# A change to a kernel

A Trainium2 kernel in Tile. Each change is traced through the code before it is run; then its result is given, and at the end why.

## The inputs

From the reference program:

~~~python
D_MODEL = 2048
BATCH = 1
SEQ = 256
DEPTH = 2
EPS = 1e-6
A_WIDTH = D_MODEL // 2
A_BLOCKS = 8
A_BLOCK = A_WIDTH // A_BLOCKS
A_CONV = 4
LRU_C = 8.0
B_WIDTH = D_MODEL // 2
B_HEAD = 64
B_HEADS = B_WIDTH // B_HEAD
B_DECAY_RANK = 64
B_AAA_RANK = 64
B_GATE_RANK = 160
B_PROJ = 3 * B_WIDTH + B_DECAY_RANK + B_AAA_RANK + B_GATE_RANK
B_SPLITS = (B_WIDTH, 2 * B_WIDTH, 3 * B_WIDTH, 3 * B_WIDTH + B_DECAY_RANK, 3 * B_WIDTH + B_DECAY_RANK + B_AAA_RANK)
B_LN_EPS = 64e-5
EVEN_IN = 2 * A_WIDTH + B_PROJ
C_WIDTH = 2 * D_MODEL
C_HEADS = 8
C_HEAD = C_WIDTH // C_HEADS
C_QKV_BLOCK = 4
C_CONV = 4
C_CHUNK = 64
D_FF = 5632
FFN_CONV = 3
N_EVEN = (DEPTH + 1) // 2
N_ODD = DEPTH // 2
kernel_name = 'hybrid_rglru_rwkv7_mlstm_convffn'
~~~

The reference program's inputs, by name, type and shape:

~~~text
x: float32 [1, 256, 2048]
even_norm: float32 [1, 2048]
even_w_in: float32 [1, 2048, 5408]
a_conv_w: float32 [1, 4, 1024]
a_conv_b: float32 [1, 1024]
a_w_r: float32 [1, 8, 128, 128]
a_b_r: float32 [1, 1024]
a_w_i: float32 [1, 8, 128, 128]
a_b_i: float32 [1, 1024]
a_lambda: float32 [1, 1024]
b_mu: float32 [1, 3360]
b_w0: float32 [1, 1024]
b_w_up: float32 [1, 64, 1024]
b_a0: float32 [1, 1024]
b_a_up: float32 [1, 64, 1024]
b_g_up: float32 [1, 160, 1024]
b_k_k: float32 [1, 1024]
b_k_a: float32 [1, 1024]
b_r_k: float32 [1, 16, 64]
b_ln_w: float32 [1, 1024]
b_ln_b: float32 [1, 1024]
even_w_out: float32 [1, 2048, 2048]
odd_norm: float32 [1, 2048]
odd_w_in: float32 [1, 2048, 8192]
c_conv_w: float32 [1, 4, 4096]
c_conv_b: float32 [1, 4096]
c_w_q: float32 [1, 1024, 4, 4]
c_w_k: float32 [1, 1024, 4, 4]
c_w_v: float32 [1, 1024, 4, 4]
c_w_if: float32 [1, 3, 4096, 16]
c_b_if: float32 [1, 16]
c_ln_w: float32 [1, 4096]
c_skip: float32 [1, 4096]
odd_w_out: float32 [1, 4096, 2048]
ffn_norm: float32 [2, 2048]
ffn_w_gate: float32 [2, 2048, 5632]
ffn_w_up: float32 [2, 2048, 5632]
ffn_conv_w: float32 [2, 3, 5632]
ffn_conv_b: float32 [2, 5632]
ffn_w_down: float32 [2, 5632, 2048]
final_norm: float32 [2048]
~~~

## The kernel

This version passes the check below. Parts that the changes do not touch are left out, as marked.

~~~python
import math
from contextlib import ExitStack
from itertools import chain
import numpy as np
import concourse.bass as bass
import concourse.tile as tile
from concourse import mybir
from concourse._compat import with_exitstack
F32 = mybir.dt.float32
F32R = mybir.dt.float32r
AF = mybir.ActivationFunctionType
ALU = mybir.AluOpType
AX = mybir.AxisListType
PSUM = bass.MemoryType.PSUM
P = 128
T = 256
D = 2048
KD = D // P
DFF = 5632
NF = DFF // P
AW = 1024
CW = 4096
NH = 16
CHUNK = 64
NCK = T // CHUNK
EPS = 1e-6
LN_EPS_B = 64e-5
LRU_C = 8.0
DEC = math.exp(-0.5)
CHEADS = 8
CTILES = 4
TICK = 4
WAITS = [2, 6, 1, 0, 2, 6, 12, 1, 1, 0, 1, 1, 1, 7]
ZSTEP = 7
EWIDE = False
PIECES = 4
SW = [4, 2]
OWAITS = [5, 2, 4]
AWAITS = [0, 4, 0, 1, 1, 3]
def wait(n):
    for _ in range(n):
        yield
_VEC = [("even_norm", KD), ("odd_norm", KD), ("ffn_norm0", KD), ("ffn_norm1", KD), ("final_norm", KD),
# ... lines 44 to 47 left out
VOFF = {}
NV = 0
# ... lines 50 to 52 left out
_CON = {"con": [("ident", P), ("ones", P)],
        "con_even": [("hones", P), ("gmask", P), ("m16T", 64), ("moffT", 64), ("bm", 4), ("id16", T), ("scan", T)],
        "con_odd": [("dmask", 384), ("bdmask", P), ("zero", 32)]}
COFF = {}
NC = {}
# ... lines 58 to 62 left out
def _constants():
    c = {g: np.zeros((P, n), np.float32) for g, n in NC.items()}
    p = np.arange(P)[:, None]
    def put(name, a):
        g, o, n = COFF[name]
        c[g][:, o:o + n] = a
# ... lines 69 to 78 left out
    put("id16", np.tile(np.eye(16).reshape(1, T), (P, 1)))
# ... lines 80 to 84 left out
class Builder:
    def __init__(self, tc, io, ctx):
        self.tc, self.nc, self.io = tc, tc.nc, io
        self.tile_pool = lambda **k: tc.tile_pool(reuse_waits="tile", **k)
        nc = self.nc
        self.n = 0
        pool = lambda name, bufs, **k: ctx.enter_context(self.tile_pool(name=name, bufs=bufs, **k))
# ... lines 92 to 96 left out
        self.vec_sb = self.const.tile([P, NV], F32, name="vec_sb")
# ... lines 98 to 104 left out
    def load_x(self, gain, low, outs):
        nc = self.nc
        res = self.act.tile([P, KD, T], F32, name="res")
# ... lines 108 to 123 left out
    def load_vec(self, gain):
        g = VOFF[gain]
        for lo, hi in ((0, g), (g + KD, NV)):
            if hi > lo:
                self.nc.sync.dma_start(out=self.vec_sb[:, lo:hi], in_=self.io["vec"][:, lo:hi])
    def vec(self, name, i=0, n=1):
        return self.vec_sb[:, VOFF[name] + i:VOFF[name] + i + n]
    def con(self, name):
        g, o, n = COFF[name]
        return self.cons[g][:, o:o + n]
    def load_con(self, group, pool, queue=None):
        self.cons[group] = pool.tile([P, NC[group]], F32, name=f"{group}_sb")
        (queue or self.nc.gpsimd).dma_start(out=self.cons[group], in_=self.io[group])
    def name(self, s):
        self.n += 1
        return f"{s}_{self.n}"
    def split(self, src, x):
        self.nc.scalar.copy(x[:, 1], src)
        self.nc.vector.tensor_tensor(out=x[:, 0], in0=src, in1=x[:, 1].bitcast(F32), op=ALU.subtract)
    def start(self, gen):
        self.tasks.append(gen)
        return gen
    def tick(self):
        for g in list(self.tasks):
            if next(g, self) is self:
                self.tasks.remove(g)
    def finish(self, *gens):
        while any(g in self.tasks for g in gens):
            self.tick()
    def chunk(self, src, n=2048, pieces=PIECES):
        nc = self.nc
        raw = self.raw.tile([P, n], F32, name=self.name("raw"), tag="raw")
        nc.sync.dma_start(out=raw, in_=src)
        hi = self.parts.tile([P, n], F32R, name=self.name("wh"), tag="wh")
        lo = self.parts.tile([P, n], F32R, name=self.name("wl"), tag="wl")
        w = n // pieces
        for i in range(pieces):
            s = slice(i * w, i * w + w)
            nc.scalar.copy(hi[:, s], raw[:, s])
            nc.vector.tensor_tensor(out=lo[:, s], in0=raw[:, s], in1=hi[:, s].bitcast(F32), op=ALU.subtract)
        return hi, lo
    def mm3(self, ps, w, c, x, start, stop):
        TE = self.nc.tensor
# ... lines 167 to 177 left out
    def psum_mm(self):
        return self.mm_ps.tile([P, 2, T], F32, name=self.name("mm"), tag="mm")
    def project(self, src, wide=True):
        w = self.chunk(src)
        ps = self.psum_mm()
        ps = ps if wide else ps[:, 0]
        for k in range(KD):
            self.mm3(ps, w, slice(k * P, k * P + P), self.x[k], k == 0, k == KD - 1)
            if k % TICK == TICK - 1:
                self.tick()
        return ps
    def projections(self, src, n, wide=True):
        ahead = [self.project(src[i], wide) for i in range(2)]
        yield from ahead
        for i in range(2, n):
            yield self.project(src[i], wide)
    def flat(self, src, nk, nm, x, done):
        w, ps = None, None
# ... lines 196 to 207 left out
    def mm3_pair(self, ps, w, c, x, start, stop):
        TE = self.nc.tensor
        hi = [w[0][:, i:i + P] for i in c]
        lo = [w[1][:, i:i + P] for i in c]
        for i in range(2):
            TE.matmul(ps[:, i], hi[i], x, start=start, stop=False)
        for i in range(2):
            TE.matmul(ps[:, i, 1], lo[i], x[:, 1], start=False, stop=stop)
    def flat_pairs(self, src, nk, npair, x, pool):
        w, ps = None, None
        for i in range(npair * nk):
# ... lines 219 to 221 left out
            if k == 0:
                ps = pool.tile([P, 2, 2, T], F32, name=self.name("mp"), tag="mp")
# ... lines 224 to 229 left out
    def norm_tile(self, k, gain):
        if gain is not None:
            self.operand(k, gain)
        self.square(k)
        if gain is None:
            self.nc.scalar.activation(self.res[k], self.res[k], AF.Copy, scale=self.vec("final_norm", k))
    def operand(self, k, gain):
        nc, a = self.nc, self.act
        x, g = self.res[k], self.vec(gain, k)
        self.x[k] = xk = a.tile([P, 2, T], F32R, name=self.name("x"), tag=f"x{k}")
        nc.scalar.activation(xk[:, 1], x, AF.Copy, scale=g)
        nc.vector.scalar_tensor_tensor(out=xk[:, 0], in0=x, scalar=g, in1=xk[:, 1].bitcast(F32),
                                       op0=ALU.mult, op1=ALU.subtract)
    def square(self, k, engine=None):
        nc, a = self.nc, self.act
        x = self.res[k]
        if k == 0:
            self.sumsq = a.tile([P, T], F32, name=self.name("ssq"), tag="ssq")
        sq = a.tile([P, T], F32, name=self.name("sq"), tag="sq", bufs=2) if k else self.sumsq
        if engine:
            engine.tensor_tensor(out=sq, in0=x, in1=x, op=ALU.mult)
        else:
            nc.scalar.activation(sq, x, AF.Square)
        if k:
            (engine or nc.vector).tensor_tensor(out=self.sumsq, in0=self.sumsq, in1=sq, op=ALU.add)
    def norm_end(self):
        self.rstd = None
        self.start(self.rstd_steps())
    def rstd_steps(self):
        nc, a = self.nc, self.act
        yield from wait(SW[0])
        ps = self.norm_psum()
        for i in range(2):
            nc.tensor.matmul(ps[:, i:i + 1], self.sumsq[:, i * P:i * P + P], self.con("ones")[:, 0:1],
                             start=True, stop=True)
        ms = a.tile([P, 2], F32, name=self.name("ms"), tag="ms")
        nc.vector.tensor_scalar(ms, ps[:, 0:2], 1.0 / D, EPS, op0=ALU.mult, op1=ALU.add)
        r = self.rsqrt(a, ms, 2)
        yield from wait(SW[1])
        self.rstd = self.row_bcast(self.norm_psum, a, r, "rstd")
    def rsqrt(self, pool, x, n):
        nc = self.nc
        r = pool.tile([P, n], F32, name=self.name("rsq"), tag=f"rsq{n}")
        nc.gpsimd.tensor_tensor(out=r, in0=x, in1=self.minus_half(n), op=ALU.pow)
        return r
    def minus_half(self, n):
        if not hasattr(self, "mh"):
            self.mh = self.const.tile([P, 8], F32, name="minus_half")
            self.nc.gpsimd.memset(self.mh, -0.5)
        return self.mh[:, 0:n]
    def row_bcast(self, psum, pool, cols, tag):
        nc = self.nc
        ps = psum()
        for i in range(2):
            dg = pool.tile([P, P], F32, name=self.name("dg"), tag="diag", bufs=2)
            nc.vector.tensor_scalar(dg, self.con("ident"), cols[:, i:i + 1], None, op0=ALU.mult)
            nc.tensor.matmul(ps[:, i * P:i * P + P], self.con("ones"), dg, start=True, stop=True)
        out = pool.tile([P, T], F32, name=self.name("bc"), tag=tag)
        nc.scalar.copy(out, ps[:, 0:T])
        return out
    def conv(self, pool, xp, ntap, wname, stride, bname, i, tag, bufs=None):
        nc = self.nc
        o = pool.tile([P, T], F32, name=self.name(tag), tag=tag, bufs=bufs)
        nc.scalar.activation(o, xp[:, ntap - 1:ntap - 1 + T], AF.Identity,
                             bias=self.vec(bname, i), scale=self.vec(wname, (ntap - 1) * stride + i))
        for j in range(ntap - 1):
            nc.vector.scalar_tensor_tensor(out=o, in0=xp[:, j:j + T], scalar=self.vec(wname, j * stride + i), in1=o,
                                           op0=ALU.mult, op1=ALU.add)
        return o
    def scaled(self, pool, ps, pad, tag, bufs=None):
        nc = self.nc
        while self.rstd is None:
            self.tick()
        n = ps.shape[0]
        o = pool.tile([P, T + 3 if pad else T], F32, name=self.name(tag), tag=tag, bufs=bufs)[0:n, 0:pad + T]
        if pad:
            nc.gpsimd.memset(o[:, 0:pad], 0.0)
        r = o[:, pad:]
        if len(ps.shape) == 3:
            nc.scalar.copy(r, ps[:, 0])
            nc.vector.tensor_tensor(out=r, in0=ps[:, 1], in1=r, op=ALU.add)
            ps = r
        nc.vector.tensor_tensor(out=r, in0=ps, in1=self.rstd[0:n], op=ALU.mult)
        return o
    def add_residual(self, m, ps, gain):
        for i in range(2):
            self.nc.vector.tensor_tensor(out=self.res[m], in0=ps[:, i], in1=self.res[m], op=ALU.add)
        if gain is not False:
            self.norm_tile(m, gain)
    def ffn(self, l, gain):
        nc, tc = self.nc, self.tc
        with ExitStack() as es:
            big = es.enter_context(self.tile_pool(name=f"ffn{l}", bufs=1))
            tmp = es.enter_context(self.tile_pool(name=f"ffnt{l}", bufs=2))
            nps = es.enter_context(self.tile_pool(name=f"ffn_ps{l}", bufs=1, space=PSUM))
            pps = es.enter_context(self.tile_pool(name=f"ffn_pp{l}", bufs=2, space=PSUM))
            self.norm_psum = lambda: nps.tile([P, T], F32, name=self.name("np"), tag="np")
# ... lines 327 to 329 left out
            for f, ps in enumerate(chain(ahead, pairs)):
# ... lines 331 to 335 left out
                ux.append(big.tile([P, 2, T], F32R, name=self.name("ux"), tag=f"u{f}"))
# ... lines 337 to 340 left out
    def even(self, gain):
        nc, tc = self.nc, self.tc
        with ExitStack() as es:
            E = self.E = es.enter_context(self.tile_pool(name="even", bufs=1))
            self.W = es.enter_context(self.tile_pool(name="evt", bufs=2))
            self.PW = es.enter_context(self.tile_pool(name="ev_ps", bufs=3, space=PSUM))
            self.PC = es.enter_context(self.tile_pool(name="ev_ps2", bufs=2, space=PSUM))
            y = [E.tile([P, 2, T], F32, name=f"y{i}", tag=f"y{i}") for i in range(8)]
            y = [t[:, i] for t in y for i in range(2)]
            self.one_mu = E.tile([P, 27], F32, name="one_minus_mu")
            ein = self.io["ein"]
            self.norm_psum = lambda: self.pw(P, T)
            low = [(self.pc(P, T), P), (self.pc(P, T), P), (self.pw(P, T), 32)]
            self.load_x("even_norm", self.io["elow"], low)
            self.load_vec("even_norm")
# ... lines 356 to 358 left out
            nc.vector.tensor_scalar(self.one_mu, self.vec("mu", 0, 27), -1.0, 1.0, op0=ALU.mult, op1=ALU.add)
            xwa, *xg = [self.shifted(self.W, p[0:n], i, "t1") for i, (p, n) in enumerate(low)]
            nc.scalar.activation(xwa[0:64], xwa[0:64], AF.Tanh)
            for t in xg:
                self.sigmoid(t, t)
            lowr = [E.tile([P, T], F32R, name=f"lowr{i}") for i in (0, 1, 4)]
            g2 = E.tile([P, 2, T], F32R, name="lowr_g")
            for r, x in zip(lowr, (xwa[0:64], xwa[64:P], xg[1])):
                n = x.shape[0]
                nc.scalar.copy(r[0:n], x)
                nc.vector.tensor_tensor(out=r[n:2 * n], in0=x, in1=r[0:n].bitcast(F32), op=ALU.subtract)
            nc.scalar.copy(lowr[2][64:96], lowr[2][0:32].bitcast(F32))
            self.split(xg[0], g2)
            lowr[2:2] = [g2[:, 1], g2[:, 0]]
            half = E.tile([P, 4, 8], F32, name="half")
            for i, b in enumerate(("w0", "a0", "a_b_r", "a_b_i")):
                nc.vector.tensor_scalar(half[:, i], self.vec(b, 0, 8), 0.5, None, op0=ALU.mult)
            self.half = half
            ps = chain([ahead], ps)
            pairs, lru = [], []
            for j in range(8):
                lw = self.wt("lora", P, 2, P, bufs=1)
                (nc.gpsimd if j else nc.sync).dma_start(out=lw, in_=self.io["lora"][j, :, 0:2])
                lru_w = self.wt("lru_w", P, 2, P, bufs=1)
                nc.gpsimd.dma_start(out=lru_w, in_=self.io["a_w"][j])
                k, r, v = (self.shifted(self.W, next(ps), 3 + 3 * j + i, t)
                           for i, t in enumerate("krv"))
                if j == 0:
                    rate = self.lru_rate()
                if j > 2:
                    self.finish(pairs[j - 3])
                pairs.append(self.start(self.rwkv_pair(j, lw, lowr, r, k, v, y[8 + j])))
                xa = self.scaled(self.W, next(ps), 3, "xa")
                ga = self.scaled(self.W, next(ps), 0, "ga")
                lru.append(self.start(self.rg_lru(j, lru_w, xa, ga, rate, y[j])))
            self.finish(*lru)
            yx = [None] * 16
            def parts(i):
                pool, tag = (E, f"y{i - 8}") if 8 <= i < 15 else (self.act, f"x{i}")
                yx[i] = pool.tile([P, 2, T], F32R, name=self.name("yx"), tag=tag)
                self.split(y[i], yx[i])
            for i in range(8):
                parts(i)
            self.flat(self.io["eoa"], 8, KD, yx[:8], lambda m, ps: self.add_residual(m, ps, False))
            self.finish(*pairs)
            for i in range(8, 16):
                parts(i)
            self.flat(self.io["eob"], 8, KD, yx[8:], lambda m, ps: self.add_residual(m, ps, gain))
    def shifted(self, pool, ps, i, tag):
        nc = self.nc
        n = ps.shape[0]
        p = self.scaled(self.W, ps, 1, "pn")
        o = pool.tile([n, T], F32, name=self.name(tag), tag=tag)
        nc.scalar.activation(o, p[:, 1:1 + T], AF.Copy, scale=self.one_mu[0:n, i:i + 1])
        nc.vector.scalar_tensor_tensor(out=o, in0=p[:, 0:T], scalar=self.vec("mu", i)[0:n], in1=o,
                                       op0=ALU.mult, op1=ALU.add)
        return o
    def pw(self, *shape):
        return self.PW.tile(list(shape), F32, name=self.name("pw"), tag="pw")
    def pc(self, *shape):
        return self.PC.tile(list(shape), F32, name=self.name("pc"), tag="pc")
    def wt(self, tag, *shape, bufs=None):
        return self.W.tile(list(shape) or [P, T], F32, name=self.name(tag), tag=tag, bufs=bufs)
    def sigmoid(self, out, x, bias=0.0):
        self.nc.scalar.activation(out, x, AF.Tanh, bias=bias, scale=0.5)
        self.nc.scalar.activation(out, out, AF.Copy, bias=0.5, scale=0.5)
    def rwkv_pair(self, j, lw, low, r, k, v, out):
        nc = self.nc
        V, A, TE = nc.vector, nc.scalar, nc.tensor
        idn = self.con("ident")
        H = (slice(0, 64), slice(64, P))
        hp = (0, 1)
        keep = lambda tag, *shape: self.wt(tag, *shape, bufs=2)
        once = lambda tag, *shape: self.wt(tag, *shape, bufs=1)
        c3 = lambda x: x.rearrange("p (c t) -> p c t", c=NCK)
        p1, p2 = self.pw(P, T), self.pw(P, T)
        hi = self.W.tile([P, 2, P], F32R, name=self.name("lh"), tag="lh", bufs=1)
        lo = self.W.tile([64, 2, P], F32R, name=self.name("ll"), tag="ll", bufs=1)
        A.copy(hi, lw)
        nc.gpsimd.tensor_tensor(out=lo, in0=lw[0:64], in1=hi[0:64].bitcast(F32), op=ALU.subtract)
        for i, p in enumerate((p1, p2)):
            TE.matmul(p, hi[:, i], low[i], start=True, stop=False)
            TE.matmul(p, lo[:, i], low[i][0:64], start=False, stop=True)
        sw, a = self.wt("t0"), once("a")
        self.sigmoid(sw, p1, self.half[:, 0, j:j + 1])
        self.sigmoid(a, p2, self.half[:, 1, j:j + 1])
        cum = self.wt("t1")
        V.tensor_tensor_scan(out=cum, data0=self.con("scan"), data1=sw, initial=0.0, op0=ALU.mult, op1=ALU.add)
        ep = once("ep", P, NCK, CHUNK + 1)
        nc.gpsimd.memset(ep[:, :, 0:1], 1.0)
        A.activation(ep[:, :, 1:], c3(cum), AF.Exp, scale=-DEC)
        epi = once("epi")
        A.activation(epi, cum, AF.Exp, scale=DEC)
        pc = keep("pc", P, NCK)
        V.tensor_copy(out=pc, in_=ep[:, :, CHUNK])
        kk = once("kk")
        A.activation(kk, k, AF.Copy, scale=self.vec("k_k", j))
        sq = self.wt("t0")
        A.activation(sq, kk, AF.Square)
        yield from wait(WAITS[0])
        ps = self.pw(P, T)
        TE.matmul(ps, self.con("hones"), sq, start=True, stop=True)
        rs = self.wt("t1")
        V.tensor_scalar(rs, ps, 1e-12, None, op0=ALU.max)
        A.activation(rs, rs, AF.Ln)
        A.activation(rs, rs, AF.Exp, scale=-0.5)
        V.tensor_tensor(out=kk, in0=kk, in1=rs, op=ALU.mult)
        t = self.wt("t0")
        V.scalar_tensor_tensor(out=t, in0=a, scalar=-1.0, in1=k, op0=ALU.add, op1=ALU.mult)
        V.scalar_tensor_tensor(out=k, in0=t, scalar=self.vec("k_a", j), in1=k, op0=ALU.mult, op1=ALU.add)
        ar = keep("ar", P, NCK, 2, CHUNK)
        bk = once("bk", P, NCK, 3, CHUNK)
        V.scalar_tensor_tensor(out=ar[:, :, 0], in0=c3(kk), scalar=-1.0, in1=ep[:, :, 0:CHUNK], op0=ALU.mult, op1=ALU.mult)
        V.tensor_tensor(out=ar[:, :, 1], in0=c3(r), in1=ep[:, :, 1:], op=ALU.mult)
        V.tensor_tensor(out=kk, in0=kk, in1=a, op=ALU.mult)
        V.tensor_tensor(out=bk[:, :, 0], in0=c3(kk), in1=c3(epi), op=ALU.mult)
        V.tensor_tensor(out=bk[:, :, 1], in0=c3(k), in1=c3(epi), op=ALU.mult)
        A.copy(bk[:, :, 2], bk[:, :, 0])
        t = self.wt("t1")
        V.scalar_tensor_tensor(out=t, in0=r, scalar=self.vec("r_k", j), in1=k, op0=ALU.mult, op1=ALU.mult)
        yield from wait(WAITS[1])
        ps = self.pw(P, T)
        TE.matmul(ps, self.con("hones"), t, start=True, stop=True)
        bonus = keep("bonus")
        V.tensor_tensor(out=bonus, in0=ps, in1=v, op=ALU.mult)
        uv = keep("uv", P, NCK, 2, CHUNK)
        ps = self.pw(P, NCK // 2, P)
        for c in range(NCK // 2):
            TE.transpose(ps[:, c], v[:, c * P:c * P + P], idn)
        for o in hp:
            V.tensor_copy(out=uv[0:64, o::2, 1], in_=ps[H[o], :, 64:P])
            A.copy(uv[64:P, o::2, 0], ps[H[o], :, 0:64])
        yield from wait(WAITS[2])
        bt = keep("bt", P, 2, NCK - 1, CHUNK)
        for h in hp:
            ps = self.pw(P, NCK - 1, P)
            for c in range(NCK - 1):
                TE.transpose(ps[:, c], bk[:, c, h:h + 2].rearrange("p a b -> p (a b)"), idn)
            A.copy(bt[:, h], ps[:, :, H[h]])
        z = lambda tag, bufs=1: self.wt(tag, P, NCK, CHUNK, bufs=bufs)
        bc = lambda x: x.unsqueeze(1).to_broadcast([x.shape[0], NCK, CHUNK])
        dt, ot, gk, gr = z("zd"), z("zo", 2), z("gk"), []
        m = {n: self.con(n) for n in ("m16T", "moffT", "gmask")}
        for h in hp:
            yield from wait(WAITS[3])
            ps = self.pw(P, NCK, P)
            for c in range(NCK):
                TE.matmul(ps[:, c], bk[H[h], c, h:h + 2], ar[H[h], c], start=True, stop=True)
            u, w = H[h], H[1 - h]
            V.tensor_tensor(out=dt[u], in0=ps[u, :, 0:CHUNK], in1=bc(m["m16T"][u]), op=ALU.mult)
            V.tensor_tensor(out=ot[u], in0=ps[u, :, 0:CHUNK], in1=bc(m["moffT"][u]), op=ALU.mult)
            V.tensor_tensor(out=gk[w], in0=ps[w, :, 0:CHUNK], in1=bc(m["gmask"][w, 0:CHUNK]), op=ALU.mult)
            gr.append(keep(f"gr{h}", P, NCK, CHUNK))
            V.tensor_tensor(out=gr[h], in0=ps[:, :, CHUNK:], in1=bc(m["gmask"][:, CHUNK:]), op=ALU.mult)
        dc, DT = self.wt("dc", P, NCK, 16), once("blocks", 32, 16, 16)
        V.tensor_reduce(out=dc, in_=dt.rearrange("p c (b j) -> p c j b", j=16), axis=AX.X, op=ALU.add)
        for c in range(NCK):
            nc.gpsimd.dma_start(out=DT[8 * c:8 * c + 8], in_=dc[:, c])
        def prod(lt, x):
            ps = self.pw(P, NCK, CHUNK)
            for c in range(NCK):
                for h in hp:
                    TE.matmul(ps[H[h], c], lt[H[h], c], x[H[h], c], start=True, stop=True)
            return ps
        yield from wait(WAITS[4])
        ps = self.pw(P, NCK, CHUNK)
        for c in range(NCK):
            for h in hp:
                TE.matmul(ps[H[h], c], gk[H[1 - h], c], uv[H[1 - h], c, h], start=True, stop=True)
        mv = z("mv", 2)
        A.copy(mv, ps)
        zz, tmp = once("zz", 32, 16, 2, 16), once("ztmp", 32, T)
        Z = zz[:, :, 0]
        yield from wait(WAITS[5])
        V.tensor_tensor(out=Z, in0=DT.rearrange("p j i -> p i j"), in1=self.con("id16")[0:32].rearrange("p (i j) -> p i j", j=16), op=ALU.add)
        for k in range(1, 15):
            w = [32, 15 - k, k]
            t = tmp[:, 0:w[1] * k].rearrange("p (i j) -> p i j", j=k)
            V.tensor_tensor(out=t, in0=DT[:, k, k + 1:].unsqueeze(2).to_broadcast(w), in1=Z[:, k:k + 1, 0:k].to_broadcast(w),
                            op=ALU.mult)
            V.tensor_tensor(out=Z[:, k + 1:, 0:k], in0=t, in1=Z[:, k + 1:, 0:k], op=ALU.add)
            if k % ZSTEP == 0:
                yield
        V.tensor_copy(out=zz[:, :, 1], in_=Z.rearrange("p i j -> p j i"))
        zc = self.wt("zc", P, NCK, 2, 16)
        for c in range(NCK):
            nc.gpsimd.dma_start(out=zc[:, c].rearrange("p a j -> p (a j)"), in_=zz[8 * c:8 * c + 8])
        yield from wait(WAITS[6])
        zf = once("zf", P, NCK, 2, CHUNK)
        V.tensor_tensor(out=zf.rearrange("p c a (b j) -> p (c a) b j", j=16),
                        in0=zc.rearrange("p c a j -> p (c a) j").unsqueeze(2).to_broadcast([P, 2 * NCK, 4, 16]),
                        in1=self.con("bm").unsqueeze(1).unsqueeze(3).to_broadcast([P, 2 * NCK, 4, 16]), op=ALU.mult)
        e, zt = z("ze"), zf[:, :, 1]
        A.copy(e, prod(ot, zf[:, :, 0]))
        yield from wait(WAITS[7])
        tt = zt
        for n in range(3):
            ps = prod(e, tt)
            tt = z("tt", 2) if n == 2 else z("tq")
            V.tensor_tensor(out=tt, in0=ps, in1=zt, op=ALU.add)
            yield from wait(WAITS[8])
        gw = once("gate", P, 2, P)
        nc.gpsimd.dma_start(out=gw, in_=self.io["lora"][j, :, 2:])
        y = once("y", P, 2, 2, CHUNK)
        s = None
        for c in range(NCK):
            x = mv[:, c]
            if s is not None:
                x = self.wt(f"x{j % 2}", P, CHUNK)
                ps = self.pc(P, CHUNK)
                for h in hp:
                    TE.matmul(ps[H[h]], ar[H[h], c, 0], s[H[h], h], start=True, stop=True)
                V.tensor_tensor(out=x, in0=ps, in1=mv[:, c], op=ALU.add)
                yield from wait(WAITS[10])
            ps = self.pc(P, CHUNK)
            for h in hp:
                TE.matmul(ps[H[h]], tt[H[h], c], x[H[h]], start=True, stop=True)
            V.tensor_copy(out=uv[H[0], c, 0], in_=ps[H[0]])
            V.tensor_copy(out=uv[H[1], c, 1], in_=ps[H[1]])
            yield from wait(WAITS[11])
            if c < NCK - 1:
                ps = self.pc(P, CHUNK)
                for h in hp:
                    TE.matmul(ps[H[h]], bt[:, h, c], uv[:, c, h], start=True, stop=True)
                sn = self.wt(f"s{j % 2}", P, 2, CHUNK)
                nc.gpsimd.memset(sn, 0.0)
                for h in hp:
                    p1 = pc[H[h], c:c + 1]
                    if s is None:
                        V.tensor_scalar(sn[H[h], h], ps[H[h]], p1, None, op0=ALU.mult)
                    else:
                        if h == 0:
                            sd = once("sd", P, 2, CHUNK)
                            A.activation(sd, s, AF.Copy, scale=pc[:, c:c + 1])
                        V.scalar_tensor_tensor(out=sn[H[h], h], in0=ps[H[h]], scalar=p1, in1=sd[H[h], h],
                                               op0=ALU.mult, op1=ALU.add)
            yp = self.pc(P, 2, CHUNK)
            R = H[c % 2]
            if s is not None:
                TE.matmul(yp[R], ar[:, c, 1], s, start=True, stop=False)
            for h in hp:
                TE.matmul(yp[R, h], gr[h][:, c], uv[:, c, h], start=s is None, stop=s is None or h == 1)
            A.copy(y[R, c // 2], yp[R])
            yield from wait(WAITS[12])
            if c < NCK - 1:
                s = sn
        gh = self.W.tile([P, 2, P], F32R, name=self.name("gh"), tag="gh", bufs=1)
        gl = self.W.tile([P, P], F32R, name=self.name("gl"), tag="gl", bufs=1)
        A.copy(gh, gw)
        nc.gpsimd.tensor_tensor(out=gl, in0=gw[:, 0], in1=gh[:, 0].bitcast(F32), op=ALU.subtract)
        nc.gpsimd.tensor_tensor(out=gh[64:96, 1], in0=gw[64:96, 1], in1=gh[64:96, 1].bitcast(F32), op=ALU.subtract)
        y3 = y.rearrange("p c h v -> p (c h) v")
        st = self.wt("st", P, 4)
        V.tensor_reduce(out=st, in_=y3, axis=AX.X, op=ALU.add)
        V.tensor_scalar(st, st, 1.0 / 64, None, op0=ALU.mult)
        V.tensor_tensor(out=y3, in0=y3, in1=st.unsqueeze(2).to_broadcast([P, 4, 64]), op=ALU.subtract)
        sq = self.wt("lnsq", P, 4, 64)
        A.activation(sq, y3, AF.Square)
        var = self.wt("var", P, 4)
        V.tensor_reduce(out=var, in_=sq, axis=AX.X, op=ALU.add)
        V.tensor_scalar(var, var, 1.0 / 64, LN_EPS_B, op0=ALU.mult, op1=ALU.add)
        rs = self.rsqrt(self.W, var, 4)
        V.tensor_tensor(out=y3, in0=y3, in1=rs.unsqueeze(2).to_broadcast([P, 4, 64]), op=ALU.mult)
        yield from wait(WAITS[13])
        ps = self.pc(P, T)
        for c in range(2):
            TE.transpose(ps[:, c * P:c * P + P], y[:, c].rearrange("p h v -> p (h v)"), idn)
        A.activation(out, ps, AF.Identity, bias=self.vec("ln_b", j), scale=self.vec("ln_w", j))
        V.tensor_tensor(out=out, in0=out, in1=bonus, op=ALU.add)
        ps = self.pc(P, T)
        TE.matmul(ps, gh[:, 0], low[3], start=True, stop=False)
        TE.matmul(ps, gh[:, 0], low[2], start=False, stop=False)
        TE.matmul(ps, gl, low[2], start=False, stop=False)
        TE.matmul(ps, gh[0:96, 1], low[4][0:96], start=False, stop=True)
        V.tensor_tensor(out=out, in0=ps, in1=out, op=ALU.mult)
    def lru_rate(self):
        nc, E = self.nc, self.E
        V = nc.vector
        lam = self.vec("a_lambda", 0, 8)
        t = lambda n: E.tile([P, 8], F32, name=n)
        e, z, z2, s, neg = t("lr_e"), t("lr_z"), t("lr_z2"), t("lr_s"), t("lr_n")
        nc.scalar.activation(e, lam, AF.Abs)
        nc.scalar.activation(e, e, AF.Exp, scale=-1.0)
        V.tensor_scalar(z, e, 2.0, None, op0=ALU.add)
        V.reciprocal(out=z, in_=z)
        V.tensor_tensor(out=z, in0=z, in1=e, op=ALU.mult)
        V.tensor_tensor(out=z2, in0=z, in1=z, op=ALU.mult)
# ... lines 646 to 649 left out
        V.tensor_tensor(out=s, in0=s, in1=z, op=ALU.mult)
        V.tensor_scalar(neg, lam, -1.0, 0.0, op0=ALU.mult, op1=ALU.max)
        p4 = t("lr_p")
        V.scalar_tensor_tensor(out=p4, in0=s, scalar=2.0, in1=neg, op0=ALU.mult, op1=ALU.add)
# ... lines 654 to 657 left out
    def rg_lru(self, i, w, xa, ga, rate, out):
        nc = self.nc
        V, A = nc.vector, nc.scalar
# ... lines 661 to 664 left out
        for n in range(2):
            ps = self.pw(P, T)
            nc.tensor.matmul(ps, w[:, n], x, start=True, stop=True)
            s = self.wt(("lru_r", "lru_i")[n], bufs=1)
            A.activation(s, ps, AF.Tanh, bias=self.half[:, 2 + n, i:i + 1], scale=0.5)
            gates.append(s)
        r, ig = gates
        a, th, a2 = self.wt("lru_a", bufs=1), self.wt("lru_t", bufs=1), self.wt("t1")
        A.activation(a, r, AF.Exp, scale=n4, bias=n4)
        A.activation(th, r, AF.Tanh, scale=p4, bias=p4)
        A.activation(a2, a, AF.Square)
        V.scalar_tensor_tensor(out=th, in0=a2, scalar=1.0, in1=th, op0=ALU.add, op1=ALU.mult)
        A.activation(th, th, AF.Sqrt)
        V.scalar_tensor_tensor(out=ig, in0=ig, scalar=1.0, in1=x, op0=ALU.add, op1=ALU.mult)
        V.scalar_tensor_tensor(out=ig, in0=ig, scalar=0.5, in1=th, op0=ALU.mult, op1=ALU.mult)
        V.tensor_tensor_scan(out=out, data0=a, data1=ig, initial=0.0, op0=ALU.mult, op1=ALU.add)
        g = self.wt("t0")
        A.activation(g, ga, AF.Square)
        A.activation(g, g, AF.Copy, bias=1.0, scale=0.044715)
        V.tensor_tensor(out=g, in0=g, in1=ga, op=ALU.mult)
        A.activation(g, g, AF.Tanh, scale=(2.0 / math.pi) ** 0.5)
        V.scalar_tensor_tensor(out=ga, in0=g, scalar=1.0, in1=ga, op0=ALU.add, op1=ALU.mult)
        V.scalar_tensor_tensor(out=out, in0=ga, scalar=0.5, in1=out, op0=ALU.mult, op1=ALU.mult)
    def odd(self, gain, folded, fold_pool):
        nc, tc = self.nc, self.tc
        V, A, TE = nc.vector, nc.scalar, nc.tensor
        io = self.io
        with ExitStack() as es:
            big = es.enter_context(self.tile_pool(name="odd", bufs=1))
            big_tile = lambda dt, n: big.tile([P, CTILES, T], dt, name=self.name(n), tag="big", bufs=17)
            self.load_con("con_odd", big)
            raws, xcs, vs = [], [], []
            gates = big.tile([P, 2, 16], F32, name="gates")
            with ExitStack() as e1:
                sml = e1.enter_context(self.tile_pool(name="odd1", bufs=2))
                psr = e1.enter_context(self.tile_pool(name="odd1_ps", bufs=2, space=PSUM))
                psa = e1.enter_context(self.tile_pool(name="odd1_acc", bufs=1, space=PSUM))
                wl, wv, fa, fv = folded
                bdm = self.con("bdmask").rearrange("p (g j) -> p g j", j=4)
                four = lambda w: w.unsqueeze(1).to_broadcast([P, 32, 4])
                nc.gpsimd.memset(gates, 0.0)
                ops = (four, bdm, wl, wv, fa, fv)
                self.norm_psum = lambda: psr.tile([P, T], F32, name=self.name("np"), tag="pr")
                ps = self.projections(io["oin"], CHEADS * CTILES)
                for h in range(CHEADS):
                    xc4, v4 = big_tile(F32, "xc"), big_tile(F32, "v")
                    vt = v4.rearrange("p a b -> p (a b)").rearrange("p (s c) -> p s c", s=2)
                    raw = big.tile([P, 384], F32, name=self.name("raw"), tag="sc", bufs=CHEADS)
# ... lines 713 to 722 left out
            with ExitStack() as e2:
                sml = e2.enter_context(self.tile_pool(name="odd2", bufs=2))
                one = e2.enter_context(self.tile_pool(name="odd2c", bufs=1))
                psw = e2.enter_context(self.tile_pool(name="odd2_ps", bufs=3, space=PSUM))
                pss = e2.enter_context(self.tile_pool(name="odd2_ps2", bufs=2, space=PSUM))
                pw = lambda *s: psw.tile(list(s), F32, name=self.name("pz"), tag="pz")
                pst = lambda *s: pss.tile(list(s), F32, name=self.name("pt"), tag="pt")
                zs = {}
                nums = self.start(self.heads_out(one, sml, pw, pst, gates, raws, vs, xcs, zs, big_tile, yx))
                for ct in range(CHEADS * CTILES):
                    while len(zs) >= 6:
# ... lines 734 to 739 left out
    def head_tile(self, h, q, xm, xc, vt, raw, gates, st, ops, sml, psr, psa):
        nc = self.nc
        V, A, TE = nc.vector, nc.scalar, nc.tensor
# ... lines 743 to 746 left out
        bl = sml.tile([P, P], F32, name=self.name("bl"), tag="bl")
        V.tensor_tensor(out=bl.rearrange("p (g j) -> p g j", j=4), in0=four(wl[:, ct]), in1=bdm, op=ALU.mult)
        bv = sml.tile([P, P + 17], F32, name=self.name("bv"), tag="bv")
        V.tensor_tensor(out=bv[:, 0:P].rearrange("p (g j) -> p g j", j=4), in0=four(wv[:, ct]), in1=bdm, op=ALU.mult)
        nc.gpsimd.tensor_copy(out=bv[:, P:], in_=fv[:, ct])
        r = sml.tile([P, T + 16], F32, name=self.name("r"), tag="r")
        nc.gpsimd.tensor_copy(out=r[:, T:], in_=fa[:, ct])
        yield from wait(OWAITS[0])
        ps = psa.tile([P, 2, P + 17], F32, name=self.name("pv"), tag="pv")
        for s in range(2):
            TE.matmul(ps[:, s], xm[:, 3 + s * P:3 + s * P + P], bv, start=True, stop=True)
        A.copy(vt[:, :, q * P:q * P + P], ps[:, :, 0:P])
        if q == 0:
            st["hv"] = sml.tile([P, 2, 17], F32, name=self.name("hv"), tag="hv")
            V.tensor_copy(out=st["hv"], in_=ps[:, :, P:])
        else:
            V.tensor_tensor(out=st["hv"], in0=ps[:, :, P:], in1=st["hv"], op=ALU.add)
        yield from wait(OWAITS[1])
        ps = psr.tile([P, T], F32, name=self.name("pr"), tag="pr")
        TE.matmul(ps, bl, xc, start=True, stop=True)
        A.copy(r[:, 0:T], ps)
        yield from wait(OWAITS[2])
        if q == 0:
            st["sc"] = [psa.tile([P, w + 16], F32, name=self.name("sc"), tag=f"sc{s}") for s, w in ((0, T), (1, P))]
# ... lines 771 to 775 left out
        V.tensor_tensor(out=gates, in0=gates, in1=hv[:, :, 0:16], op=ALU.add)
        V.tensor_scalar(hv[:, :, 16], hv[:, :, 16], -1.0 / 512, None, op0=ALU.mult)
        for s, (o, w) in enumerate(((0, T), (T, P))):
            A.copy(raw[:, o:o + w], sc[s][:, 0:w])
            V.tensor_tensor(out=gates[:, s], in0=sc[s][:, w:], in1=gates[:, s], op=ALU.add)
        for s in range(2):
            V.tensor_scalar(vt[:, s], vt[:, s], hv[:, s, 16:17], None, op0=ALU.add)
    def heads_out(self, one, sml, pw, pst, gates, raws, vs, xcs, zs, big_tile, yx):
        nc = self.nc
        V, A = nc.vector, nc.scalar
        crow, gm = yield from self.gate_rows(one, sml, pw, gates)
        for h in range(CHEADS):
            s, num = yield from self.attend(h, sml, pw, pst, raws[h], vs[h], crow, gm)
            y4 = xcs[h]
            yb = [big_tile(F32R, "yx") for _ in range(2)]
            for q in range(CTILES):
                ct = h * CTILES + q
                while ct not in zs:
                    yield
                z = zs.pop(ct)
# ... lines 796 to 804 left out
    def fold(self, one):
        w = one.tile([P, 3, 32, 4], F32, name="wqkv")
        wl = one.tile([P, 32, 4], F32, name="wl")
        fa = one.tile([P, 32, 16], F32, name="fold_a")
        fv = one.tile([P, 32, 17], F32, name="fold_v")
        return self.start(self.fold_steps(one, w, wl, fa, fv)), (wl, w[:, 2], fa, fv)
    def fold_steps(self, one, w, wl, fa, fv):
        nc = self.nc
        V = nc.vector
        yield from wait(20)
        nc.gpsimd.dma_start(out=w, in_=self.io["wqkv"])
        wk = one.tile([P, 32, 4, 4], F32, name="wk_rep", tag="wif")
        nc.gpsimd.dma_start(out=wk, in_=self.io["wk_rep"])
        yield from wait(8)
        V.tensor_tensor(out=wk, in0=wk, in1=w[:, 0].unsqueeze(2).to_broadcast([P, 32, 4, 4]), op=ALU.mult)
        V.tensor_reduce(out=wl, in_=wk, axis=AX.X, op=ALU.add)
        V.tensor_reduce(out=fv[:, :, 16], in_=w[:, 2], axis=AX.X, op=ALU.add)
        for b in range(4):
            t = slice(b * 8, b * 8 + 8)
            for n in range(3):
                wr = one.tile([P, 8, 4, 16], F32, name=self.name("wif"), tag="wif")
                nc.gpsimd.dma_start(out=wr, in_=self.io["wif"][n, :, t])
                yield from wait(8)
                V.tensor_tensor(out=wr, in0=wr, in1=w[:, n, t].unsqueeze(3).to_broadcast([P, 8, 4, 16]), op=ALU.mult)
                dst = fv[:, t, 0:16] if n == 2 else fa[:, t]
# ... lines 830 to 834 left out
    def gate_rows(self, one, sml, pw, gates):
        nc = self.nc
        V, A, TE = nc.vector, nc.scalar, nc.tensor
        idn = self.con("ident")
        bif = one.tile([8, 2], F32, name="bif")
        nc.gpsimd.dma_start(out=bif, in_=self.io["bif"])
        r = lambda tag: sml.tile([P, T], F32, name=self.name("row"), tag=tag)[0:8]
# ... lines 842 to 849 left out
        ip, fp = pre
        yield from wait(4)
        ln = r("sbc")
        zero = self.con("zero")[0:8, 0:1].to_broadcast([8, T])
        A.activation(ln, fp, AF.Abs)
        A.activation(ln, ln, AF.Exp, scale=-1.0)
        V.tensor_scalar(ln, ln, 1.0, None, op0=ALU.add)
        A.activation(ln, ln, AF.Ln)
        V.scalar_tensor_tensor(out=fp, in0=fp, scalar=0.0, in1=ln, op0=ALU.min, op1=ALU.subtract)
        F, c, m = r("sbc"), one.tile([8, T], F32, name="crow"), ln
        V.tensor_tensor_scan(out=F, data0=fp, data1=zero, initial=0.0, op0=ALU.add, op1=ALU.add)
        V.tensor_tensor(out=ip, in0=ip, in1=F, op=ALU.subtract)
        V.tensor_tensor_scan(out=c, data0=ip, data1=zero, initial=0.0, op0=ALU.max, op1=ALU.max)
        V.tensor_tensor(out=m, in0=F, in1=c, op=ALU.add)
        yield from wait(4)
        gm = one.tile([P, 2, 2, 8], F32, name="gm_cols")
        ps = pw(P, 2, 2, 8)
# ... lines 867 to 869 left out
        V.tensor_copy(out=gm, in_=ps)
# ... lines 871 to 873 left out
    def attend(self, h, sml, pw, pst, raw, v, crow, gm):
        nc = self.nc
        V, A, TE = nc.vector, nc.scalar, nc.tensor
        ps = pw(P, T)
        ch = sml.tile([8, T], F32, name=self.name("ch"), tag="ch", bufs=1)
        V.tensor_scalar(ch, crow, self.con("ident")[0:8, h:h + 1], None, op0=ALU.mult)
        TE.matmul(ps, self.con("ones")[0:8], ch, start=True, stop=True)
        yield from wait(AWAITS[0])
        d = sml.tile([P, 384], F32, name=self.name("dec"), tag="dec")
        for s, (o, w) in enumerate(((0, T), (T, P))):
            V.scalar_tensor_tensor(out=d[:, o:o + w], in0=ps[:, s * P:], scalar=gm[:, 0, s, h:h + 1],
                                   in1=self.con("dmask")[:, o:o + w], op0=ALU.subtract, op1=ALU.max)
        A.activation(d, d, AF.Exp, scale=-1.0)
        V.scalar_tensor_tensor(out=d, in0=raw, scalar=512.0 ** -0.5, in1=d, op0=ALU.mult, op1=ALU.mult)
        yield from wait(AWAITS[1])
        ones = self.con("ones")[:, 0:1]
        st = sml.tile([P, 2, 2], F32, name=self.name("st"), tag="st")
        for s in range(2):
# ... lines 892 to 895 left out
            V.tensor_copy(out=st[:, 0, s:s + 1], in_=ps)
        yield from wait(AWAITS[2])
        num = sml.tile([P, CTILES, T], F32, name=self.name("num"), tag="num", bufs=1)
        acc = None
        for q in range(CTILES):
# ... lines 901 to 904 left out
            sq = sml.tile([P, T], F32, name=self.name("nsq"), tag="nsq")
# ... lines 906 to 908 left out
            else:
                V.tensor_tensor(out=sq, in0=acc, in1=sq, op=ALU.add)
                acc = sq
            yield from wait(AWAITS[3])
        yield from wait(AWAITS[4])
        for s in range(2):
            ps = pst(P, 1)
# ... lines 916 to 919 left out
        V.tensor_tensor(out=den, in0=den, in1=gm[:, 1, :, h], op=ALU.max)
        A.activation(den, den, AF.Square)
        V.tensor_scalar(var, var, 1.0 / 512, None, op0=ALU.mult)
        V.scalar_tensor_tensor(out=var, in0=den, scalar=EPS, in1=var, op0=ALU.mult, op1=ALU.add)
        rs = self.rsqrt(sml, var, 2)
        yield from wait(AWAITS[5])
        return self.row_bcast(lambda: pst(P, T), sml, rs, "sbc"), num
    def build(self):
# ... lines 928 to 930 left out
        with ExitStack() as es:
            fold, folded = self.fold(es.enter_context(self.tile_pool(name="fold", bufs=1, side="right")))
# ... lines 933 to 948 left out
def trunk_kernel(ctx, tc, io):
    Builder(tc, io, ctx).build()
def _by_cols(w):
    k, m = w.shape
    return np.ascontiguousarray(w.reshape(k // P, P, m // P, P).transpose(2, 1, 0, 3)).reshape(m // P, P, -1)
def _flat(w):
    k, m = w.shape
    t = w.reshape(k // P, P, m // P, P).transpose(2, 0, 1, 3).reshape(-1, 16, P, P)
    return np.ascontiguousarray(t.transpose(0, 2, 1, 3)).reshape(-1, P, 2048)
def _pairs(ws):
    n, k, _, _ = ws.shape
    t = ws.reshape(n, k // P, P, 2, P).transpose(0, 1, 3, 2, 4).reshape(-1, 16, P, P)
    return np.ascontiguousarray(t.transpose(0, 2, 1, 3)).reshape(-1, P, 2048)
def _feat(v):
    v = np.asarray(v)
    return v.reshape(-1, P).T
def _arrange(I):
    I = {k: np.asarray(v) for k, v in I.items()}
# ... lines 967 to 1014 left out
def kernel(**inputs):
    import concourse.bacc as bacc
    from concourse.bass_utils import run_bass_kernel_spmd
    nc = bacc.Bacc("TRN2", target_bir_lowering=False, num_devices=1)
    arrays = _arrange(inputs)
    io = {n: nc.dram_tensor(n, a.shape, mybir.dt.from_np(a.dtype), kind="ExternalInput").ap() for n, a in arrays.items()}
    io["out"] = nc.dram_tensor("out", (P, KD, T), F32, kind="ExternalOutput").ap()
    with tile.TileContext(nc) as tc:
        trunk_kernel(tc, io)
    r = run_bass_kernel_spmd(nc, [arrays], core_ids=[0])
    return np.ascontiguousarray(r.results[0]["out"].transpose(2, 1, 0).reshape(T, D))[None]
~~~

## The check

Each version is built for the chip and then run in the instruction-level simulator with its race detector on. The run must end, and the outputs must be finite and agree with the reference within bounds. A version can fail by a data race, a semaphore race, a deadlock, NaN or inf, wrong values, a read of memory that it has not written, or a refusal by the build. The simulator fills memory that was never written with NaN and refuses most reads of bytes that still belong to an earlier tile. Tile gives a tile its slot at its first write; tiles of one tag take their slots in the order in which the code first writes them, while other ready work may be reordered; a deadlock over slots is found when the kernel is built. The race detector takes semaphore waits and drains, with what follows from them, as order. Queue order serves between TensorE's matmuls and transposes, except in the row-tile case below; on another engine it does not order a compute instruction's write after an earlier compute instruction's read, whatever the distance. It also counts as data races, when nothing orders them, two engines on one PSUM bank and 32-partition quadrant, reads included; two matmuls from different row tiles of one tiling mode into one bank and quadrant; and two Pool instructions in which different Q7 cores both read or both write the same 16 partitions, the cores being counted from each operand's start partition. A wait on an engine's compute instruction covers its earlier compute instructions. Most reads of SBUF or PSUM bytes last written under another tensor's name are refused, padding included.

## Change 1, to the kernel above

~~~diff
--- before.py
+++ after.py
@@ -374,6 +374,9 @@
             for i, b in enumerate(("w0", "a0", "a_b_r", "a_b_i")):
                 nc.vector.tensor_scalar(half[:, i], self.vec(b, 0, 8), 0.5, None, op0=ALU.mult)
             self.half = half
+            self.id64 = E.tile([P, CHUNK], F32, name="id64")
+            idn = self.con("ident")
+            nc.gpsimd.tensor_tensor(out=self.id64, in0=idn[:, 0:CHUNK], in1=idn[:, CHUNK:], op=ALU.add)
             ps = chain([ahead], ps)
             pairs, lru = [], []
             for j in range(8):
@@ -521,12 +524,14 @@
                     TE.matmul(ps[H[h], c], lt[H[h], c], x[H[h], c], start=True, stop=True)
             return ps
         yield from wait(WAITS[4])
-        ps = self.pw(P, NCK, CHUNK)
+        ps = self.pw(P, NCK, 2, CHUNK)
         for c in range(NCK):
             for h in hp:
-                TE.matmul(ps[H[h], c], gk[H[1 - h], c], uv[H[1 - h], c, h], start=True, stop=True)
-        mv = z("mv", 2)
-        A.copy(mv, ps)
+                TE.matmul(ps[H[h], c, 0], ar[H[h], c, 0], idn[H[h], H[h]], start=True, stop=True)
+            for h in hp:
+                TE.matmul(ps[H[h], c, 1], gk[H[1 - h], c], uv[H[1 - h], c, h], start=True, stop=True)
+        am = self.wt("am", P, NCK, 2, CHUNK, bufs=2)
+        A.copy(am, ps)
         zz, tmp = once("zz", 32, 16, 2, 16), once("ztmp", 32, T)
         Z = zz[:, :, 0]
         yield from wait(WAITS[5])
@@ -559,49 +564,48 @@
             yield from wait(WAITS[8])
         gw = once("gate", P, 2, P)
         nc.gpsimd.dma_start(out=gw, in_=self.io["lora"][j, :, 2:])
-        y = once("y", P, 2, 2, CHUNK)
-        s = None
+        ps = self.pw(P, NCK, 2, CHUNK)
         for c in range(NCK):
-            x = mv[:, c]
-            if s is not None:
-                x = self.wt(f"x{j % 2}", P, CHUNK)
-                ps = self.pc(P, CHUNK)
-                for h in hp:
-                    TE.matmul(ps[H[h]], ar[H[h], c, 0], s[H[h], h], start=True, stop=True)
-                V.tensor_tensor(out=x, in0=ps, in1=mv[:, c], op=ALU.add)
-                yield from wait(WAITS[10])
+            o = 0 if c else 1
+            for h in hp:
+                TE.matmul(ps[H[h], c, o:], tt[H[h], c], am[H[h], c, o:], start=True, stop=True)
+        g = z("tq")[:, 1:]
+        A.copy(g, ps[:, 1:, 0])
+        V.tensor_copy(out=uv[H[0], :, 0], in_=ps[H[0], :, 1])
+        V.tensor_copy(out=uv[H[1], :, 1], in_=ps[H[1], :, 1])
+        yield from wait(WAITS[9])
+        ps = self.pw(P, 2 * NCK, CHUNK)
+        for h in hp:
+            for c in range(1, NCK - 1):
+                TE.matmul(ps[H[h], c - 1], g[H[h], c - 1], bt[H[h], h, c], start=True, stop=True)
+        for h in hp:
+            for c in range(1, NCK):
+                TE.matmul(ps[H[h], c + 1], g[H[h], c - 1], gr[h][H[h], c], start=True, stop=True)
+        for c in range(NCK - 1):
+            for h in hp:
+                TE.matmul(ps[H[h], c + 5], bt[:, h, c], uv[:, c, h], start=True, stop=True)
+        mr = once("mr", P, 2 * NCK - 3, CHUNK)
+        sn = keep("sn", P, NCK - 1, CHUNK)
+        V.tensor_tensor(out=sn, in0=ps[:, 5:], in1=pc[:, 0:NCK - 1].unsqueeze(2).to_broadcast([P, NCK - 1, CHUNK]), op=ALU.mult)
+        V.tensor_tensor(out=mr[:, 0:2], in0=ps[:, 0:2], in1=self.id64.unsqueeze(1).to_broadcast([P, 2, CHUNK]), op=ALU.add)
+        V.tensor_tensor(out=mr[:, 2:], in0=ps[:, 2:5], in1=ar[:, 1:, 1], op=ALU.add)
+        for c in range(1, NCK - 1):
+            yield from wait(WAITS[10])
             ps = self.pc(P, CHUNK)
             for h in hp:
-                TE.matmul(ps[H[h]], tt[H[h], c], x[H[h]], start=True, stop=True)
-            V.tensor_copy(out=uv[H[0], c, 0], in_=ps[H[0]])
-            V.tensor_copy(out=uv[H[1], c, 1], in_=ps[H[1]])
-            yield from wait(WAITS[11])
-            if c < NCK - 1:
-                ps = self.pc(P, CHUNK)
-                for h in hp:
-                    TE.matmul(ps[H[h]], bt[:, h, c], uv[:, c, h], start=True, stop=True)
-                sn = self.wt(f"s{j % 2}", P, 2, CHUNK)
-                nc.gpsimd.memset(sn, 0.0)
-                for h in hp:
-                    p1 = pc[H[h], c:c + 1]
-                    if s is None:
-                        V.tensor_scalar(sn[H[h], h], ps[H[h]], p1, None, op0=ALU.mult)
-                    else:
-                        if h == 0:
-                            sd = once("sd", P, 2, CHUNK)
-                            A.activation(sd, s, AF.Copy, scale=pc[:, c:c + 1])
-                        V.scalar_tensor_tensor(out=sn[H[h], h], in0=ps[H[h]], scalar=p1, in1=sd[H[h], h],
-                                               op0=ALU.mult, op1=ALU.add)
-            yp = self.pc(P, 2, CHUNK)
+                TE.matmul(ps[H[h]], mr[H[h], c - 1], sn[H[h], c - 1], start=True, stop=True)
+            V.scalar_tensor_tensor(out=sn[:, c], in0=ps, scalar=pc[:, c:c + 1], in1=sn[:, c], op0=ALU.mult, op1=ALU.add)
+        yield from wait(WAITS[11])
+        y = once("y", P, 2, 2, CHUNK)
+        ps = self.pc(P, 2, 2, CHUNK)
+        for c in range(NCK):
             R = H[c % 2]
-            if s is not None:
-                TE.matmul(yp[R], ar[:, c, 1], s, start=True, stop=False)
             for h in hp:
-                TE.matmul(yp[R, h], gr[h][:, c], uv[:, c, h], start=s is None, stop=s is None or h == 1)
-            A.copy(y[R, c // 2], yp[R])
-            yield from wait(WAITS[12])
-            if c < NCK - 1:
-                s = sn
+                TE.matmul(ps[R, c // 2, h], gr[h][:, c], uv[:, c, h], start=True, stop=c == 0)
+                if c:
+                    TE.matmul(ps[R, c // 2, h], mr[H[h], c + 1], sn[H[h], c - 1], start=False, stop=True)
+        A.copy(y, ps)
+        yield from wait(WAITS[12])
         gh = self.W.tile([P, 2, P], F32R, name=self.name("gh"), tag="gh", bufs=1)
         gl = self.W.tile([P, P], F32R, name=self.name("gl"), tag="gl", bufs=1)
         A.copy(gh, gw)
~~~

### Trace

1. The diff, hunk by hunk.
- Hunk 1 (`even`): new SBUF tile `id64` [128, 64] in pool `E`, written by one GpSimd add of the two column halves of `ident`.
- Hunk 2 (`rwkv_pair`): the `pw` tile grows to [128, 4, 2, 64] and receives `ar` transposed beside the `gk`·`uv` product. Tag `am` (bufs 2) replaces `mv`.
- Hunk 3: the chunk loop is replaced by three batched PSUM stages (two `pw` tiles, `pc` tiles). New are `g` (tag `tq`), `mr` (bufs 1) and the tag `sn` (bufs 2). Tags `x0/x1`, `s0/s1` and `sd` go, with the `sn` memset. `y` is produced from one `pc` tile [128, 2, 2, 64].

2. `id64`. The instruction reads `idn[:, 0:64]` and `idn[:, 64:]` and writes all 128 partitions. All three operands start at partition 0, so Q7 core k touches partitions 16k to 16k+15 in each. All operands are in SBUF, which GpSimd may use. The load of `con` and the contents of `ident` are left out. The write is traced before the `j` loop, so it precedes the read in `mr[:, 0:2]`.

3. Bank sizes. [4, 2, 64] fp32 is 512 × 4 = 2048 bytes, one bank. [8, 64] is also 2048 bytes. [2, 2, 64] is 1024 bytes, padded to a bank. The passing `pw(P, NCK, P)` is already 2048 bytes, so `PW` stays at 3 banks and `PC` at 2.

4. The rule that governs the new matmuls. The Trainium skill, "TensorE: Matmul & The Clock Gate", states that the row tile comes from the start partition of `lhsT` and `rhs`, and the column tile from the output's start partition in PSUM. The Trainium skill, "PSUM — Partial Sum Buffer", states that different row tiles may not write one bank at once, and that doing so in one bank and quadrant gave error 1004 or silently wrong sums. Queue order does not serve across row tiles of one tiling mode that write one bank and quadrant. The new matmuls of hunk 2 are listed below as (K, M, row start, output partitions).

5. Hunk 2, trip c = 0:
- `ps[H[0], 0, 0]` from `ar[H[0]]`, `idn[H[0], H[0]]`: (64, 64, row 0, out 0–63).
- `ps[H[1], 0, 0]`: (64, 64, row 64, out 64–127).
- `ps[H[0], 0, 1]` from `gk[H[1]]`, `uv[H[1], 0, 0]`: (64, 64, row 64, out 0–63).
- `ps[H[1], 0, 1]` from `gk[H[0]]`, `uv[H[0], 0, 1]`: (64, 64, row 0, out 64–127).

The first and third have the same 64×64 tiling, rows 0 and 64, and both write quadrants 0–1 of the one bank. The second and fourth do the same on quadrants 2–3. Trips c = 1, 2, 3 repeat the pattern.

6. Does anything order the first and third? They write columns 0–63 and 64–127 of the tile, so no bytes overlap. Both are TensorE instructions, for which Tile gives queue order only, and live row tiles are meant to have their own PSUM tile. There is no `yield`, reader or new tile between them.

Could a wait on the third's inputs cover the first? `gk` and `uv` come from VectorE and ScalarE work on earlier PSUM tiles, traced before `WAITS[4]`. Those waits cover earlier matmuls, not the `ar` matmul issued two places before. Even if c = 0 carried such waits, trip c = 1 has no new inputs: row 0 into quadrants 0–1 follows row 64 into the same quadrants with nothing between.

In the old loop, quadrants 0–1 were written only from row 64 and quadrants 2–3 only from row 0, so each quadrant saw one row tile. The added `ar` matmuls break that. This is a bank conflict of the kind the check counts, and it is reached at j = 0 on every schedule.

7. Hunk 3, first stage. `tt[H[h], c]` with `am[H[h], c, o:]` writes `ps[H[h]]`: row and output halves match, one row tile per quadrant. At c = 0, `o = 1`, so `ps[:, 0, 0]` is unwritten, and `A.copy(g, ps[:, 1:, 0])` starts at chunk 1 and skips it. The `uv` copies read `ps[:, :, 1]`, written for all four chunks. The ScalarE and VectorE reads share one bank of one tile, and Tile serializes same-bank pairs of two engines within a tensor. `am` is fully written by `A.copy(am, ps)`.

8. Tag `tq`, bufs 1. Its n = 1 tile was last read by `prod(e, tt)` at n = 2, whose result goes to tag `tt`. So the slot is free for `g`. Only chunks 1–3 of the tile are written, and `g[H[h], c - 1]` reads exactly those, indices 0–2.

9. Second stage. Slots 0–1 (c = 1, 2) and 2–4 (c = 1, 2, 3) are 64×64 with row equal to output half. Slots 5–7 use `bt[:, h, c]` and `uv[:, c, h]`, K = 128, a different tiling mode, outside the stated rule. All eight slots are written once with `start=True`. The cleared bits leave data intact, and nothing accumulates here. `mr` has 5 slots: 0–1 from `ps[:, 0:2]`, 2–4 from `ps[:, 2:5]`. Each VectorE op has one PSUM input.

10. State loop. At c = 1 it reads `mr[:, 0]`, `sn[:, 0]` and updates `sn[:, 1]` to pc₁·((I + GᵀB)ᵀ s₀) plus the term already scaled by pc₁. At c = 2 it reads `mr[:, 1]`, `sn[:, 1]` and updates `sn[:, 2]`. With u = u₀ + G·s this equals the old pc·(s + btᵀ·uv). All three `sn` slots are written before these reads, so the removed memset leaves no hole.

11. Output stage, trip c = 1, R = 64–127:
- h = 0: (128, 64) with `start=True`, then `mr[H[0], 2]`, `sn[H[0], 0]`: (64, 64, row 0, out 64–127).
- h = 1: (128, 64), then `mr[H[1], 2]`: (64, 64, row 64, out 64–127).

Rows 0 and 64 again write one bank and quadrants 2–3. Only a K = 128 matmul lies between them, in queue order, with no wait. Trip c = 2 does this on quadrants 0–1 and c = 3 on 2–3. This is a second conflict, later than step 6. The accumulation groups themselves open and close one at a time, so the written-bits would give the right sums.

12. Space and slots. `am` adds 4096 bytes against `mv`'s 2048. `mr` adds 1280, `sn` 1536 and `id64` 256, while `x0/x1` free 1024, `s0/s1` 2048 and `sd` 512. The net growth is 1536 bytes per partition. The total cannot be formed because the pools of `__init__` are left out. Each new PSUM tile is consumed in the segment that writes it. `am` has the same lifetime and bufs as `mv`, ending earlier. `mr` is written in the last phase, as `y` is, after `finish(pairs[j - 3])` spacing; no slot cycle shows in the printed lines.

13. Weighing. A build refusal for space or a slot deadlock is possible but not shown. The arithmetic and first-write checks close. The conflict of steps 5–6, `ps[H[h], c, 0]` against `ps[H[h], c, 1]` from opposite row tiles, is certain and is met first, in pair 0. The conflict of step 11 follows it. The forecast is a data race in a PSUM bank.

Verdict before the run: it fails with a data race (chance of passing: 4 in 100).

### Result

The version failed with a data race.

~~~text
PsumBankConflict: PSUM bank conflict (core 0): PE WRITE(pw_140_1018) and the earlier PE WRITE(pw_140_1018) both use PSUM bank 5, partitions 0-31, and nothing orders them: the earlier instruction is PE instruction #461 and engine PE is only synchronized with PE instructions through #446. PSUM collision: two Tensor Engine matmuls from different row tiles (stationary operands at SBUF partitions 0 and 64, tiling mode 64x64) write the same PSUM bank quadrant (partitions 0-63 and 0-63) without ordering. The PE array runs different row tiles of one tiling mode concurrently; on trn2 this is NRT error 1004 (PSUM_COLLISION) at 4 or more fp32 columns per matmul and silently wrong sums at 1-2 columns.
Prior Instruction I-1019 :  PE Matmult wait:S[Activation_49]>=102 out=[dt.float32@pw_140_1018_set:[[512, 64], [1, 64]]] in=[dt.float32@con_sb_71_set:[[256, 64], [1, 64]], dt.float32@ar_100_781_set:[[512, 64], [1, 64]]] start_tensor_calc=True stop_tensor_calc=True tile_size=(64, 64) tile_position=(0, 0) 
Current Instruction I-1021 :  PE Matmult out=[dt.float32@pw_140_1018_set+64:[[512, 64], [1, 64]]] in=[dt.float32@uv_117_902_set+32768:[[512, 64], [1, 64]], dt.float32@gk_125_940_set+16384:[[256, 64], [1, 64]]] start_tensor_calc=True stop_tensor_calc=True tile_size=(64, 64) tile_position=(64, 0) 
~~~

## Trying a fix

Steps 5 and 6 found this: I-1019 (`ar`, row tile 0) and I-1021 (`gk`·`uv`, row tile 64) both write `pw_140_1018`, bank 5. Each row tile needs its own PSUM tile. Step 11's conflict in the output tile is mended likewise, one tile per `h`.

~~~diff
--- before.py
+++ after.py
@@ -525,12 +525,15 @@
             return ps
         yield from wait(WAITS[4])
-        ps = self.pw(P, NCK, 2, CHUNK)
+        am = self.wt("am", P, NCK, 2, CHUNK, bufs=2)
+        ps = self.pw(P, NCK, CHUNK)
         for c in range(NCK):
             for h in hp:
-                TE.matmul(ps[H[h], c, 0], ar[H[h], c, 0], idn[H[h], H[h]], start=True, stop=True)
+                TE.matmul(ps[H[h], c], ar[H[h], c, 0], idn[H[h], H[h]], start=True, stop=True)
+        A.copy(am[:, :, 0], ps)
+        ps = self.pw(P, NCK, CHUNK)
+        for c in range(NCK):
             for h in hp:
-                TE.matmul(ps[H[h], c, 1], gk[H[1 - h], c], uv[H[1 - h], c, h], start=True, stop=True)
-        am = self.wt("am", P, NCK, 2, CHUNK, bufs=2)
-        A.copy(am, ps)
+                TE.matmul(ps[H[h], c], gk[H[1 - h], c], uv[H[1 - h], c, h], start=True, stop=True)
+        A.copy(am[:, :, 1], ps)
         zz, tmp = once("zz", 32, 16, 2, 16), once("ztmp", 32, T)
         Z = zz[:, :, 0]
@@ -598,12 +601,12 @@
         yield from wait(WAITS[11])
         y = once("y", P, 2, 2, CHUNK)
-        ps = self.pc(P, 2, 2, CHUNK)
-        for c in range(NCK):
-            R = H[c % 2]
-            for h in hp:
-                TE.matmul(ps[R, c // 2, h], gr[h][:, c], uv[:, c, h], start=True, stop=c == 0)
+        for h in hp:
+            ps = self.pc(P, 2, CHUNK)
+            for c in range(NCK):
+                R = H[c % 2]
+                TE.matmul(ps[R, c // 2], gr[h][:, c], uv[:, c, h], start=True, stop=c == 0)
                 if c:
-                    TE.matmul(ps[R, c // 2, h], mr[H[h], c + 1], sn[H[h], c - 1], start=False, stop=True)
-        A.copy(y, ps)
+                    TE.matmul(ps[R, c // 2], mr[H[h], c + 1], sn[H[h], c - 1], start=False, stop=True)
+            A.copy(y[:, :, h], ps)
         yield from wait(WAITS[12])
         gh = self.W.tile([P, 2, P], F32R, name=self.name("gh"), tag="gh", bufs=1)
~~~

Each quadrant of each bank now sees one 64-row tile between readers, and the two copies fill all of `am` and all of `y`. SBUF sizes stay the same; each pair takes one more `pw` and one more `pc` tile, each copied out in its own segment. The remaining risk is K = 128 groups continued by 64-row matmuls, or a later fault that the first one hid. A pass is likely. Chance of passing: 85 in 100.

The patched version passed the check.

The run confirms that splitting the shared PSUM tile, so that each quadrant of a bank has one 64-row tile, closes the reported conflict, and that the sizes, slots and values hold in the simulator; the patched version was not run on a chip. It cures the fault and keeps the batched stages. It gives up one shared tile and one joint copy at each place, for one more `pw` and one more `pc` tile per pair. The output hunk was not tested alone, so its need is not proven. The try's sentence "Each row tile needs its own PSUM tile" is too strict: each of the two `pw` tiles of the patched version is still written from rows 0 and 64, but in different quadrants, and that is enough.

## Why change 1 failed

The deciding rule is from the Trainium skill, "PSUM — Partial Sum Buffer": matmuls from different row tiles must not write one bank and quadrant at the same time, even at disjoint columns.

Before the change, the `gk` matmul stood alone in its tile, so each quadrant saw one row tile. The output stage used K = 128 matmuls only, over the block-diagonal `s`.

A chip would be harmed: that skill page reports error 1004 from 4 fp32 columns per matmul, and these write 64 (not run on a chip).

The trace in hindsight. Steps 5 and 6 decided it: they named the first and third matmuls of trip c = 0, the pair that the message prints.

The message does not give `j`; pair 0 is likely. The failing version was built and ran, which settles step 12's doubts about space and slot deadlock.

Step 11's conflict was never reached, so whether it fires across the K = 128 matmul in between is not run; the patched version removes the pairing of opposite row tiles. It still continues K = 128 groups with 64-row matmuls, and that passed. Step 2 rested on the left-out contents of `ident`, step 12 on left-out pools. The passing run supports steps 2 and 9 and the arithmetic of step 10, with `sn` in its changed layout and no memset, in the simulator only.

To carry over. When several 64×64 matmuls are merged into one PSUM tile, list each one's operand start partition against its output partitions. Two row starts writing the same quadrants of one bank with no wait between them can collide even at disjoint columns, and queue order does not separate them. Two row starts in different quadrants of the bank do not conflict.
